# A change to a kernel

A Trainium2 kernel in raw Bass. Each change is traced through the code before it is run; then its result is given, and at the end why.

## The inputs

From the reference program:

~~~python
D_MODEL = 1024
BATCH = 1
SEQ = 1024
DEPTH = 2
DEC_BATCH = 8
DEC_SEQ = 4
PAST_LEN = 8192
PAGE_SIZE = 128
MIX_W = D_MODEL
N_MIXERS = 4
BRANCH_W = MIX_W // N_MIXERS
S5_CH = 16
S5_GROUPS = BRANCH_W // S5_CH
S5_STATE = 64
HGRN_HEADS = 4
HGRN_DK = 64
HGRN_DV = BRANCH_W // HGRN_HEADS
MLSTM_HEADS = 4
MLSTM_DH = BRANCH_W // MLSTM_HEADS
RET_HEADS = 4
RET_DK = 32
RET_DV = BRANCH_W // RET_HEADS
ROPE_BASE = 10000.0
CHUNK = 64
EPS = 1e-6
LOGI_PAD = -1e30
PROJ_SIZES = (
    BRANCH_W, BRANCH_W,
    HGRN_HEADS * HGRN_DK, HGRN_HEADS * HGRN_DK, BRANCH_W, BRANCH_W,
    BRANCH_W, BRANCH_W, BRANCH_W, BRANCH_W, MLSTM_HEADS, MLSTM_HEADS, BRANCH_W,
    RET_HEADS * RET_DK, RET_HEADS * RET_DK, BRANCH_W, BRANCH_W,
)
D_IN = sum(PROJ_SIZES)
kernel_name = 'hymba_style_s5_hgrn2_mlstm_retnet_step'
~~~

The reference program's inputs, by name, type and shape:

~~~text
x_prompt: float32 [1, 1024, 1024]
x_sample: float32 [8, 4, 1024]
state_s5_re: float32 [2, 8, 16, 64]
state_s5_im: float32 [2, 8, 16, 64]
state_hgrn: float32 [2, 8, 4, 64, 64]
state_mlstm_C: float32 [2, 8, 4, 64, 64]
state_mlstm_n: float32 [2, 8, 4, 64]
state_mlstm_m: float32 [2, 8, 4]
state_ret: float32 [2, 8, 4, 32, 64]
norm_w: float32 [2, 1024]
w_in: float32 [2, 1024, 3592]
w_out: float32 [2, 1024, 1024]
final_norm_w: float32 [1024]
s5_lambda_re: float32 [2, 16, 64]
s5_lambda_im: float32 [2, 16, 64]
s5_B_re: float32 [2, 16, 64, 16]
s5_B_im: float32 [2, 16, 64, 16]
s5_C_re: float32 [2, 16, 16, 64]
s5_C_im: float32 [2, 16, 16, 64]
s5_D: float32 [2, 256]
s5_log_dt: float32 [2, 16]
s5_w_glu: float32 [2, 256, 256]
hgrn_lb_logits: float32 [2, 256]
mlstm_b_i: float32 [2, 4]
mlstm_b_f: float32 [2, 4]
~~~

## The kernel

This version passes the check below. Parts that the changes do not touch are left out, as marked.

~~~python
from contextlib import ExitStack
import numpy as np
import concourse.bass as bass
from concourse import mybir
F32 = mybir.dt.float32
F32R = mybir.dt.float32r
U8 = mybir.dt.uint8
ALU = mybir.AluOpType
ACT = mybir.ActivationFunctionType
AX = mybir.AxisListType.X
P = 128
D = 1024
KT = D // P
SEQ, DEPTH, NB, DSEQ = 1024, 2, 8, 4
PAST = 8192
HALF = SEQ // 2
TS = NB * DSEQ
W = HALF + TS
WP = HALF + P
CH = 128
NCH = HALF // CH
WC = 264
# ... lines 23 to 33 left out
BLOCK = {b[0]: b for b in BLOCKS}
# ... lines 35 to 39 left out
    def inc(self, key):
        assert key in self.value and key not in self.fired, (self.name, key)
        self.fired.add(key)
        return self.sem, self.unit
    def at(self, key):
        return self.sem, self.value[key]
class Chain:
    def __init__(self, nc, ctx, name):
        self.sem, self.n = ctx.enter_context(nc.semaphore(name)), 0
    def inc(self):
        self.n += 1
        return self.sem, 1
    def now(self):
        return self.sem, self.n
class Bank:
    def __init__(self, nc, ctx, name, uses, tensor):
        self.t = tensor
        self.full = Signal(nc, ctx, name + "_full", uses)
        self.free = Signal(nc, ctx, name + "_free", uses)
    def claim(self, pe, key):
        i = self.full.keys.index(key)
        if i:
            pe.wait_ge(*self.free.at(self.full.keys[i - 1]))
def pieces_of_block(n, name):
    odd = n % 2
    kinds = ([(j, m) for j in range(2) for m in range(1 + odd)] if BLOCK[name][3] == "ch"
             else [(t,) for t in range(NCH + odd)])
    return [(n, name) + k for k in kinds]
def weave(a, b):
# ... lines 69 to 75 stand in the diff
        return out
    a, b = groups(a), groups(b)
    out, i, j = [], 0, 0
    while i < len(a) or j < len(b):
        if j >= len(b) or (i < len(a) and i * len(b) <= j * len(a)):
            out += a[i]
            i += 1
        else:
            out += b[j]
            j += 1
    return out
def long_piece(k):
    return BLOCK[k[1]][3] == "ch" and k[0] % 2 == 0
def make_plan(parts):
    passes = range(2 * DEPTH)
    def project(n, br, after=None):
# ... lines 92 to 102 left out
    def mix(n, br):
        if br not in parts:
            return []
        cs, out = range(NCH + n % 2), []
        if br == "hg":
            out += [((br, n, 0), x) for x in ("A0", "AX", "A1")]
            for c in cs:
                more = c + 1 in cs
                out += [((br, n, c), "B0")]
                out += [((br, n, c + 1), "A0")] * more
                out += [((br, n, c), "P")]
                out += [((br, n, c + 1), "AX")] * more
                out += [((br, n, c), "Q")]
                out += [((br, n, c - 1), "D")] * (c > 0)
                out += [((br, n, c), "I")] * (c == NCH)
                out += [((br, n, c), "C")]
                out += [((br, n, c + 1), "A1")] * more
                out += [((br, n, c), "N")]
                out += [((br, n, c), "S")] * (c == NCH)
            out += [((br, n, cs[-1]), "D")]
            return out
        for c in cs:
            out.append(((br, n, c), "B0"))
            if c:
                out.append(((br, n, c - 1), "D"))
            out += [((br, n, c), "I")] * (c == NCH)
            out += [((br, n, c), "C"), ((br, n, c), "N")]
            out += [((br, n, c), "S")] * (c == NCH)
        return out + [((br, n, cs[-1]), "D")]
    def norm(n):
        return [(("norm", n), t) for t in range(NCH + n % 2)]
    def outs(n):
        return [(("out", n), (n, b, t)) for b in range(4) for t in range(NCH + n % 2)]
    def s5set(l):
        return [(("s5set", l), x) for x in ("e", "v", "w", "s")] if "s5" in parts else []
    def s5(n, stages):
        return [(("s5", n), x) for x in stages] if "s5" in parts else []
# ... lines 140 to 144 left out
    plan = first + weave(project(0, "hg", {"hg_f": [(("hgpre", 0), None)]}), s5set(0)[:2]) + head[:k] + s5set(0)[2:]
    head = head[k:]
    filler = []
    for n in passes:
# ... lines 149 to 151 left out
        half = project(n, "s5", {"s5_x": s5(n, "u")})
        if n + 1 in passes:
            plan += weave(mix(n, "rt"), half + norm(n + 1))
            plan += weave(s5(n, "wysgz"), project(n + 1, "hg", {"hg_f": [(("hgpre", n + 1), None)]}))
# ... lines 156 to 168 stand in the diff
DLEV = [16, 8, 4, 2, 1]
DB = 32
CONST = {}
def constants():
# ... lines 173 to 192 left out
    at, cols = 0, []
    for k, a in parts.items():
        a = np.asarray(a, np.float32)
        full = np.zeros((P, a.shape[1]), np.float32)
# ... lines 197 to 209 left out
    for half in range(2):
# ... lines 211 to 218 left out
def trunk_kernel(nc, inp, out, parts=("hg", "ml", "rt", "s5")):
    plan = make_plan(parts)
    ctx = ExitStack()
    with ctx:
        def sb(name, shape, dt=F32):
            return ctx.enter_context(nc.sbuf_tensor(name, shape, dt))
        def signal(name, keys, unit=1):
            return Signal(nc, ctx, name, keys, unit)
        def tiles_of(n):
            return range(NCH + n % 2)
        def chunk_len(c):
            return CH if c < NCH else TS
        def cols(c):
            return slice(c * CH, c * CH + chunk_len(c))
        def outs_of(n):
            return [(n, b, t) for b in range(4) for t in tiles_of(n)]
        steps = list(dict.fromkeys(s for s, _ in plan))
        norm_tiles = [(s[1], t) for s in steps if s[0] == "norm" for t in tiles_of(s[1])]
        final_tiles = [("final", t) for t in range(2 * NCH + 1)]
        all_tiles = norm_tiles + final_tiles
        tslot = {k: i % 2 for i, k in enumerate(all_tiles)}
# ... lines 240 to 242 left out
        w_loads, proj_uses = [], []
        for s, part in plan:
            if s[0] == "norm":
                proj_uses += [("norm", s[1], part, g) for g in range(2)]
            elif s[0] == "proj" and part[0] == "mm":
                if part[1] == pieces_of_block(*s[1:])[0]:
                    w_loads.append(s[1:])
                proj_uses.append(part[1])
            elif s[0] == "out":
# ... lines 252 to 257 stand in the diff
        oslot = {k: i % 3 for i, k in enumerate(out_pieces)}
        last_piece = {b: [k for k in pieces if k[:2] == b][-1] for b in in_blocks}
        mixes = [s for s in steps if s[0] in ("hg", "ml", "rt")]
# ... lines 261 to 263 left out
        def mix_rows(br, n):
            if br == "hg" and n % 2:
                return [8, 9]
            return {"s5": [0, 1], "hg": [2, 3], "ml": [4, 5], "rt": [6, 7]}[br]
        def mix_order(n):
# ... lines 269 to 275 stand in the diff
                score_keys += [s + (i,) for i in range(4)]
            elif s[0] == "s5" and part == "w":
                score_keys.append(s + (0,))
                upd_keys += [s + ("w",)] * odd
# ... lines 280 to 303 left out
        psum = ctx.enter_context(nc.psum_tensor("psum", [P, 8, 512], F32))
        PB = [Bank(nc, ctx, f"proj{i}", [k for k in proj_uses if bank_of[k] == i], psum[:, i, :]) for i in range(3)]
        scores = Bank(nc, ctx, "scores", score_keys, psum[:, 3:5, :])
        outb = Bank(nc, ctx, "outb", mixes, psum[:, 5, :])
        aux = Bank(nc, ctx, "aux", aux_keys, psum[:, 6, :])
        upd = Bank(nc, ctx, "upd", upd_keys, psum[:, 7, :])
        const = sb("const", [P, inp["c_packed"].shape[1]])
        cm = sb("cm", [P, inp["c_masks"].shape[1]], U8)
        def C(name):
# ... lines 313 to 327 stand in the diff
        mv = sb("mv", [P, 4, 2])
        rs = sb("rs", [P, 4])
        ST = sb("ST", [P, 4, CH])
        STs = sb("STs", [TS, 4, TS])
# ... lines 332 to 341 left out
        hq2 = sb("hq2", [P, 2, 2 * W])
        D32 = sb("D32", [P, 4, DB])
# ... lines 344 to 348 left out
        class Carve:
            def __init__(self, name, size):
                self.t, self.at, self.size, self.name = sb(name, [P, size]), 0, size, name
            def take(self, *shape, rows=P):
# ... lines 353 to 362 left out
        R1.at = 0
        hq, hk, hcum = R1.take(2 * W), R1.take(2 * W), R1.take(2 * W)
        hv, hgate = R1.take(5, 256), R1.take(5, 256)
        at = R1.at
        E = R1.take(10, 2 * CH)
        R1.at = at
        hf, hu = R1.take(2 * W), R1.take(2 * W)
        R1.at = 0
        rq, rk = R1.take(4, W), R1.take(W)
        rv, rgate = R1.take(5, 256), R1.take(5, 256)
        at = R1.at
        rtab, rtmp = R1.take(4, W), R1.take(2, HALF)
        R1.at = at
        xt, normw = R1.take(2, D), R1.take(D)
# ... lines 377 to 380 left out
        G_, SP_, M_, WK_, A_ = range(5)
        R2.at = 0
# ... lines 383 to 385 left out
        at = R2.at
        ct = [R2.take(8 * 9 * 16) for _ in range(2)]
        R2.at = at
        cWT = R2.take(8, 2, P)
        cK = cW.rearrange("p r q s c -> p (r q s c)")[0:16, :].rearrange("p (g x) -> p g x", g=16)
        R2.at = 0
        ux, U = R2.take(2, W), R2.take(16, 72)
        sG = R2.take(2, 8, 64)
        at = R2.at
        sX, sE = R2.take(2, 8, 65), R2.take(2, 8, 64)
        R2.at = at
        yT = R2.take(2, W)
        R2.at = at + 8 * 65 * 2 + 1024
        sMx = R2.take(16 * P)
        sWT, sT = sMx.rearrange("p (q r x) -> p q r x", q=8, r=2), sMx.rearrange("p (g x) -> p g x", g=16)
        at = R2.at
        sV = R2.take(2, 8, P)
        R2.at = at
        stmp = [R2.take(8, 64) for _ in range(2)]
        R2.at = at
        yg = R2.take(2, W)
        R2.at = at + 2048
# ... lines 408 to 416 left out
        s5c = sb("s5c", [P, DEPTH, 3, 8])
        s5v = sb("s5v", [P, 26, 16])
        s5i = sb("s5i", [P, 16], mybir.dt.int32)
        s5x = sb("s5x", [P, 2, 8])
# ... lines 421 to 427 left out
        yd = nc.dram_tensor("yd", (256, W), F32, kind="Internal").ap()
        vexp = [QE.rearrange("p l a t -> p (l a t)")[0:TS, 768 + 512 * i:1280 + 512 * i] for i in range(2)]
# ... lines 430 to 435 stand in the diff
            if n >= 2:
                return x_rows(x1, n, t)
            return x_rows(inp["x_prompt"][0], n, t) if t < NCH else inp["x_sample"].rearrange("b s d -> (b s) d")
        const_in = signal("const_in", ["packed"], 16)
        small_in = signal("small_in", ["masks", "b_i", "b_f"], 16)
        row_in = signal("row_in", ["re", "im", "dt", "lb", "D"], 16)
# ... lines 442 to 453 stand in the diff
        th_keys = [k for k in pieces if BLOCK[k[1]][4] == "av"]
        th_done = signal("th_done", th_keys)
        xo_in = [signal(f"xo_in{s}", [k for k in out_pieces if oslot[k] == s], 16) for s in range(3)]
        xo_sum = signal("xo_sum", out_pieces)
        xo_out = [signal(f"xo_out{s}", [k for k in out_pieces if oslot[k] == s], 16) for s in range(3)]
        rot_done = signal("rot_done", range(2 * DEPTH))
        ml_clear = signal("ml_clear", range(2 * DEPTH))
        tab_in = signal("tab_in", range(2 * DEPTH), 16)
        pool_done = Chain(nc, ctx, "pool_done")
        act_done = Chain(nc, ctx, "act_done")
        dve_done = Chain(nc, ctx, "dve_done")
# ... lines 465 to 489 left out
        m_out = signal("m_out", [(l, i) for l in range(DEPTH) for i in range(2)], 16)
        ss_in = signal("ss_in", [m + (i,) for m in samples for i in range(ss_parts[m[0]])], 16)
        ss_new = signal("ss_new", samples)
        ss_out = signal("ss_out", [m + (i,) for m in samples for i in range(ss_parts[m[0]])], 16)
        last_prompt = [m for m in mixes if m[1] % 2 and m[2] == NCH - 1]
        ps_parts = {"hg": 4, "ml": 8, "rt": 1}
        ps_out = signal("ps_out", [m + (i,) for m in last_prompt for i in range(ps_parts[m[0]])], 16)
# ... lines 497 to 505 left out
        s5_in = {i: signal(f"s5_in_{i}", s5n, 16) for i in ("E", "W", "G", "T", "V", "Y")}
# ... lines 507 to 516 left out
        s5_dve = signal("s5_dve", [s + (i,) for s in s5n for i in ("skip", "cube", "gelu", "mixed")])
        s5_out = signal("s5_out", [s + (i, b) for s in s5n if s[1] % 2 for i in range(2) for b in "dp"], 16)
# ... lines 519 to 524 left out
        def before(keys, key, back=1):
            i = keys.index(key)
            return keys[i - back] if i >= back else None
# ... lines 528 to 542 left out
        def by_chunk(buf, j, at, ln, rows=slice(0, P)):
# ... lines 544 to 551 left out
        def weight_columns(k):
# ... lines 553 to 556 left out
            return inp["w_in"][l][:, c0:c0 + width], width
        @block.sync
        def _(sp):
# ... lines 560 to 566 stand in the diff
                if prev is not None:
                    if prev in final_tiles:
# ... lines 569 to 579 stand in the diff
            sp.dma_start(dt_pairs, inp["s5_log_dt"].rearrange("l (q a) -> (l q) a", a=2)).then_inc(*row_in.inc("dt"))
            sp.dma_start(param_rows[0:16, 0, :], inp["s5_lambda_re"].rearrange("l (q a) p -> (l q) (a p)", a=2)).then_inc(*row_in.inc("re"))
            sp.dma_start(param_rows[0:16, 1, :], inp["s5_lambda_im"].rearrange("l (q a) p -> (l q) (a p)", a=2)).then_inc(*row_in.inc("im"))
            sp.dma_start(param_rows[0:4, 3, :], inp["hgrn_lb_logits"].rearrange("l (j p) -> (l j) p", p=P)).then_inc(*row_in.inc("lb"))
            sp.dma_start(param_rows[0:4, 4, :], inp["s5_D"].rearrange("l (j p) -> (l j) p", p=P)).then_inc(*row_in.inc("D"))
            sp.dma_start(const[:, :], inp["c_packed"]).then_inc(*const_in.inc("packed"))
            load_x((0, 0))
            sp.dma_start(cm_wide, inp["c_masks"]).then_inc(*small_in.inc("masks"))
            sp.dma_start(gb[:, 0:2], inp["mlstm_b_i"].rearrange("l h -> h l")).then_inc(*small_in.inc("b_i"))
            sp.dma_start(gb[:, 2:4], inp["mlstm_b_f"].rearrange("l h -> h l")).then_inc(*small_in.inc("b_f"))
            norm_weights(0)
            load_x((0, 1))
            for k in w_loads[:2]:
                src, width = weight_columns(k)
# ... lines 594 to 597 left out
            for s, part in plan:
# ... lines 599 to 694 left out
                elif s[0] == "proj" and part == ("mm", pieces_of_block(*s[1:])[0]):
                    n = s[1]
                    if s[2] == "ml_ifg" and n % 2:
                        if n // 2:
                            sp.wait_ge(*pre_dve.at(("mlpre", n - 2, 0)))
                        sp.dma_start(m0[:, :], inp["state_mlstm_m"][n // 2].rearrange("b h -> h b")).then_inc(*m_in.inc(n // 2))
                    if s[2] == "rt_qk":
                        m = [m for m in hg_mixes if m[1] == n]
                        if m:
                            sp.wait_ge(*y_done.at(m[-1]))
# ... lines 705 to 710 stand in the diff
                    sp.dma_start(out["d_mlstm_m"][l].rearrange("b h -> h b"),
                                 rows[:, M_, HALF + DSEQ - 1:W:DSEQ]).then_inc(*m_out.inc((l, 0)))
                    sp.dma_start(out["p_mlstm_m"][l].rearrange("b h -> h b"), rows[:, M_, HALF - 1:HALF]).then_inc(*m_out.inc((l, 1)))
                elif s in samples and part in ("B0", "D"):
                    l = s[1] // 2
                    i = samples.index(s)
                    if i and part == "B0":
                        prev = samples[i - 1]
                        sp.wait_ge(*ss_out.at(prev + (ss_parts[prev[0]] - 1,)))
# ... lines 720 to 753 left out
                elif s[0] == "out":
# ... lines 755 to 758 left out
                    if prev is not None:
                        sp.wait_ge(*xo_out[slot].at(prev))
                    c = slice(k[1] * 256, (k[1] + 1) * 256)
                    sp.dma_start(xo[0:chunk_len(k[2]), slot, :], x_src(n, k[2])[:, c]).then_inc(*xo_in[slot].inc(k))
                    for kk in ([ks[i - 2]] if i >= 2 else []) + (ks[-2:] if i == len(ks) - 1 else []):
                        sp.wait_ge(*xo_sum.at(kk))
# ... lines 765 to 790 stand in the diff
            blocks = list(in_blocks)
            def split_low():
                b = blocks.pop(0)
                prev = before(in_blocks, b, 2)
                if prev is not None:
                    pool.wait_ge(*PB[bank_of[last_piece[prev]]].full.at(last_piece[prev]))
                pool.wait_ge(*whi_done.at(b))
                width = BLOCK[b[1]][2]
                for g in range(4):
                    ks = slice(2 * g, 2 * g + 2)
                    nc.gpsimd.tensor_tensor(wlo[:, hslot[b], ks, 0:width], wraw[:, wslot[b], ks, 0:width],
                                            whi[:, hslot[b], ks, 0:width].bitcast(F32), ALU.subtract).then_inc(*wlo_done.inc(b + (g,)))
# ... lines 803 to 808 stand in the diff
            for s, part in plan:
                if s[0] == "norm":
                    if part == 0:
# ... lines 812 to 819 left out
                    nc.gpsimd.tensor_scalar(rs[0:T, :], mv[0:T, :, 1], EPS if s[0] == "rt" else 4 * EPS, 4.0,
                                            ALU.add, ALU.mult).then_inc(*pool_done.inc())
# ... lines 822 to 826 left out
        def _(act):
            act.wait_ge(*pool_setup.at("all"))
            blocks = list(in_blocks)
            def split_high():
# ... lines 831 to 836 left out
                nc.scalar.activation(whi[:, hslot[b], :, 0:width], wraw[:, wslot[b], :, 0:width], ACT.Copy).then_inc(*whi_done.inc(b))
            loads = list(w_loads[2:])
            def load_until(i):
                while loads and len(w_loads) - len(loads) <= i:
                    k = loads.pop(0)
                    prev = before(w_loads, k, 2)
                    if prev[1] == "wo":
                        act.wait_ge(*PB[bank_of[(prev[0], prev[2], tiles_of(prev[0])[-1])]].full.at((prev[0], prev[2], tiles_of(prev[0])[-1])))
                    else:
                        act.wait_ge(*whi_done.at(prev))
                        act.wait_ge(*wlo_done.at(prev + (3,)))
# ... lines 848 to 858 stand in the diff
                                     accum_out=ssq[0:r, tslot[k]:tslot[k] + 1]).then_inc(*ssq_done.inc(k))
            act.wait_ge(*row_in.at("D"))
            nc.scalar.activation(param_rows[0:16, 2, :].rearrange("p (a x) -> p a x", a=2), dt_pairs.rearrange("p (a o) -> p a o", o=1).broadcast_to([16, 2, 64]),
# ... lines 862 to 864 left out
            nc.scalar.activation(s5v[:, 0:3, :], aux.t[:, 0:48].rearrange("p (k x) -> p k x", k=3), ACT.Copy).then_inc(*params.inc("s5"))
            nc.scalar.activation(s5d[:, :, :], aux.t[:, 52:56].rearrange("p (l j) -> p l j", l=DEPTH), ACT.Copy).then_inc(*params.inc("D"))
            act.wait_ge(*params.at("D"))
# ... lines 868 to 872 left out
            def take_piece(k):
                n, name = k[:2]
                bank = PB[bank_of[k]]
# ... lines 876 to 917 left out
                elif name == "s5_x":
                    hi = min(at + ln, HALF)
                    parts_ = [(at, hi, 8, 0)] + [(HALF, W, DSEQ, HALF)] * (at + ln > HALF)
                    for a, e, tau, base in parts_:
                        size = HALF if base == 0 else TS
                        dst = ux[:, k[2], base:base + size].rearrange("p (t b) -> p t b", t=tau)[:, :, (a - base) // tau:(e - base) // tau]
# ... lines 924 to 927 left out
            for s, part in plan:
                if s[0] == "norm":
# ... lines 930 to 939 left out
                    for g in range(2):
                        u = ("norm", n, t, g)
                        act.wait_ge(*PB[bank_of[u]].full.at(u))
# ... lines 943 to 945 left out
                if s[0] == "proj" and part == ("mm", pieces_of_block(*s[1:])[0]):
                    load_until(w_loads.index(s[1:]) + 1)
                if split_after(s, part):
# ... lines 949 to 954 stand in the diff
                    take_piece(part[1])
                elif s[0] == "s5set" and part == "p2":
# ... lines 957 to 961 left out
                    act.wait_ge(*act_done.now())
                    nc.scalar.activation(cs, ph, ACT.Sin, scale=-0.5, bias=C("halfpi")).then_inc(*vec_act.inc("sin"))
                elif s[0] == "s5set" and part == "e":
                    l = s[1]
                    act.wait_ge(*aux.full.at(s + ("C",)))
                    for ri in range(2):
                        for f in range(2):
                            for a in range(2):
                                src = aux.t[64 * a:64 * a + 64, (2 * ri + f) * P:(2 * ri + f + 1) * P].rearrange("p (q a c) -> p q a c", q=4, a=2)[:, :, a, :]
# ... lines 971 to 973 left out
                elif s[0] == "s5set" and part == "w":
# ... lines 975 to 979 left out
                    for r in range(2):
                        act.wait_ge(*scores.full.at(s + (2 + r,)))
                        for a in range(2):
                            dst = cK.rearrange("p (q a) x -> p q a x", a=2)[:, 4 * r:4 * r + 4, a, :]
# ... lines 984 to 1133 left out
                elif s in mixes and part == "D":
                    br, n, c = s
                    T = chunk_len(c)
                    mk_ = s + ("mixed",)
                    act.wait_ge(*aux.full.at(mk_))
                    nc.scalar.activation(mixT[:, mix_rows(br, n)[0]:mix_rows(br, n)[1] + 1, cols(c)],
                                         aux.t[:, 0:256].rearrange("p (j t) -> p j t", j=2)[:, :, 0:T], ACT.Copy).then_inc(*aux.free.inc(mk_))
                elif s[0] == "final":
                    square_sum(("final", part))
        @block.vector
        def _(dve):
            keep_phase = []
            def settle():
                dve.wait_ge(*dve_done.now())
# ... lines 1148 to 1152 left out
            nc.vector.tensor_tensor(lb[:, 4:6], lb[:, 0:2], mx, ALU.subtract).then_inc(*dve_done.inc())
            nc.vector.tensor_tensor(lb[:, 6:8], lb[:, 2:4], mx, ALU.subtract).then_inc(*lb_done.inc("diff"))
# ... lines 1155 to 1161 left out
            nc.vector.tensor_copy(cm[:, :], cm_wide).then_inc(*dve_done.inc())
            nc.vector.tensor_tensor(lb[:, 0:2], lb[:, 6:8], mx, ALU.mult).then_inc(*dve_done.inc())
            nc.vector.tensor_tensor(lb[:, 2:4], lb[:, 4:6], mx, ALU.mult).then_inc(*lb_done.inc("all"))
# ... lines 1165 to 1172 stand in the diff
                n, name = k[:2]
                bank = PB[bank_of[k]]
                ps, at, ln = piece_psum(k)
# ... lines 1176 to 1178 left out
                if kind == "av":
# ... lines 1180 to 1188 left out
                    if name == "s5_g":
                        v, dst = th[:, i, 0:ln], mixT[:, k[2], at:at + ln]
                    else:
                        v, dst = th[0:ln, i, 0:256], gate_of[name[:2]][0:ln, at, :]
# ... lines 1193 to 1217 left out
            for s, part in plan:
# ... lines 1219 to 1253 left out
                    def tt(o, a, b, op):
                        nc.vector.tensor_tensor(o, a, b, op).then_inc(*dve_done.inc())
# ... lines 1256 to 1407 left out
                elif s[0] == "s5" and part == "u":
# ... lines 1409 to 1412 left out
                    k = last_piece[(n, "s5_x")]
                    dve.wait_ge(*PB[bank_of[k]].full.at(k))
                    mls = [m for m in mixes if m[0] == "ml" and m[1] == n]
# ... lines 1416 to 1422 stand in the diff
                        nc.vector.tensor_tensor(o, a, b, op).then_inc(*(inc or dve_done.inc()))
                    if not odd:
                        if n:
                            dve.wait_ge(*s5_out.at(("s5", n - 1, 1, "p")))
                        nc.vector.memset(s5x[:, :, :], 0.0).then_inc(*dve_done.inc())
# ... lines 1428 to 1451 stand in the diff
                    settle()
                    tt(sX[:, 0, :, 1:65], t, u, ALU.add)
# ... lines 1454 to 1459 left out
                    nc.vector.tensor_copy(s5x[:, :, :], sX[:, :, :, 64]).then_inc(*dve_done.inc())
# ... lines 1461 to 1704 left out
                elif s in mixes and part == "N":
# ... lines 1706 to 1737 left out
                    else:
                        src = outb.t[0:T, 0:256].rearrange("p (h v) -> p h v", h=4)
# ... lines 1740 to 1766 left out
                    nc.vector.tensor_tensor(yf, yf, rs[0:T, :].rearrange("p (h o) -> p h o", o=1).broadcast_to([T, 4, 64]), ALU.mult).then_inc(*y_done.inc(s))
                elif s[0] == "out":
                    k = part
                    r, sl = chunk_len(k[2]), oslot[k]
# ... lines 1771 to 1779 stand in the diff
        @block.tensor
        def _(pe):
            pe.wait_ge(*const_in.at("packed"))
# ... lines 1783 to 1787 left out
            for s, part in plan:
                if s[0] == "norm":
                    for t in [part]:
                        r = chunk_len(t)
                        pe.wait_ge(*h_done.at((s[1], t)))
                        for g in range(2):
                            u = ("norm", s[1], t, g)
                            bank = PB[bank_of[u]]
# ... lines 1796 to 1800 left out
                elif s[0] == "proj" and part[0] in ("mm", "mm2"):
                    b, n = s[1:], s[1]
                    pe.wait_ge(*whi_done.at(b))
                    sl = hslot[b]
                    for k in [part[1]]:
                        bank = PB[bank_of[k]]
# ... lines 1807 to 2025 left out
                            mm = nc.tensor.matmul(scores.t[p0:p0 + dk, 0 if br == "rt" else h // 2, :], kT[0:T, h * dk:(h + 1) * dk], vexp[h % 2],
                                                  start=True, stop=True)
# ... lines 2028 to 2047 left out
                        mm = nc.tensor.matmul(o, stt[0:T, h, 0:T], v(h), start=br == "ml", stop=True)
# ... lines 2049 to 2077 left out
                elif s in mixes and part == "D":
                    br, n, c = s
                    T = chunk_len(c)
                    pe.wait_ge(*y_done.at(s))
                    xk = s + ("mixed",)
                    aux.claim(pe, xk)
# ... lines 2084 to 2089 stand in the diff
                        if s5n:
                            pe.wait_ge(*s5_dve.at(("s5", n, "mixed")))
                        done = [k for k in aux_keys if k[0] not in ("s5set", "params") and k[1] <= n]
                        if done:
                            pe.wait_ge(*aux.free.at(done[-1]))
                    b = (n, "wo", k[1])
                    if k[2] == 0:
                        pe.wait_ge(*wr_in[wslot[b]].at(b))
                    bank = PB[bank_of[k]]
# ... lines 2099 to 2104 stand in the diff
OUTPUTS = {
    "y_prompt": (1, SEQ, D), "y_sample": (NB, DSEQ, D),
    "p_s5_re": (DEPTH, 1, 16, 64), "p_s5_im": (DEPTH, 1, 16, 64), "p_hgrn": (DEPTH, 1, 4, 64, 64),
# ... lines 2108 to 2113 left out
def kernel(**inputs):
# ... lines 2115 to 2120 left out
    inp = {k: nc.dram_tensor("in_" + k, a.shape, mybir.dt.from_np(a.dtype), kind="ExternalInput").ap() for k, a in arrays.items()}
# ... lines 2122 to 2125 left out
~~~

## The check

Each version is built for the chip and then run in the instruction-level simulator with its race detector on. The run must end, and the outputs must be finite and agree with the reference within bounds. A version can fail by a data race, a semaphore race, a deadlock, NaN or inf, wrong values, a read of memory that it has not written, or a refusal by the build. The simulator fills memory that was never written with NaN and refuses most reads of bytes that still belong to an earlier tile.

## Change 1, to the kernel above

~~~diff
--- before.py
+++ after.py
@@ -69,7 +69,7 @@
     def groups(steps):
         out = []
         for x in steps:
-            if out and (x[1] in ("A0", "AX", "A1", "P", "Q", "N", "u", "store") or x[1] is None or isinstance(x[1], tuple) and x[1][0] == "take"):
+            if out and (x[0][0] == "final" or x[1] in ("A0", "AX", "A1", "P", "Q", "N", "u", "store") or x[1] is None or isinstance(x[1], tuple) and x[1][0] == "take"):
                 out[-1].append(x)
             else:
                 out.append([x])
@@ -156,13 +156,20 @@
             head = mix(n + 1, "hg")
             filler = weave(outs(n), s5set(1)) if n == 0 else outs(n)
         else:
-            last, o = [(("final",), t) for t in range(2 * NCH + 1)], outs(n)
-            k = 3 * (NCH + 1)
-            tail = o[k:k + 2]
+            done = [(("final",), t) for t in range(2 * NCH + 1)]
+            a = [(("last",), (0,) + k) for k in LAST_ORDER]
+            m = mix(n, "rt")
+            k = m.index((("rt", n, NCH), "I")) if m else 0
+            early = []
+            for i in range(6):
+                early += done[i:i + 1] * (i < NCH) + a[i:i + 1]
+            plan += weave(m[:k], half + early)
+            plan += s5(n, "w") + a[6:9] + s5(n, ["w2"]) + a[9:12] + s5(n, ["w3"]) + a[12:15] + m[k:k + 1] + s5(n, "ys") + m[k + 1:] + a[15:17]
+            plan += s5(n, "g") + a[17:18] + s5(n, "z") + a[18:]
             for t in range(NCH + 1):
-                tail += o[k + 2 + t:k + 3 + t] + last[NCH + t:NCH + t + 1]
-            plan += weave(mix(n, "rt"), half + s5(n, "wys")) + s5(n, "gz") + weave(o[:k], last[:NCH]) + tail
+                plan += [(("last",), (1, b, t)) for b in range(4)] + done[NCH + t:NCH + t + 1]
     return plan
+LAST_ORDER = [(b, t) for b in (0, 1) for t in range(3)] + [(b, t) for b in (0, 1) for t in (3, 4)] + [(b, t) for b in (2, 3) for t in range(NCH + 1)]
 LEVELS = [64, 32, 16, 8, 4, 2, 1]
 NL = len(LEVELS)
 SLEV = [2, 1]
@@ -252,6 +259,10 @@
                 if part[2] == 0:
                     w_loads.append((s[1], "wo", part[1]))
                 proj_uses.append(part)
+            elif s[0] == "last":
+                if part[0] == 0 and part[1] < 2 and part[2] == 0:
+                    w_loads.append((2 * DEPTH - 1, "wo", part[1]))
+                proj_uses.append(s + part)
         bank_of = {k: i % 3 for i, k in enumerate(proj_uses)}
         wslot = {k: i % 2 for i, k in enumerate(w_loads)}
         hslot = {k: i % 2 for i, k in enumerate(in_blocks)}
@@ -269,7 +280,7 @@
             return [k for br in ("s5", "hg", "ml", "rt") for k in mix_rows(br, n)]
         score_keys, upd_keys, aux_keys = [], [], [("params", -1)]
         for s, part in plan:
-            odd = s[0] != "final" and s[1] % 2
+            odd = s[0] not in ("final", "last") and s[1] % 2
             if s[0] == "s5set" and part == "e":
                 aux_keys.append(s + ("C",))
             elif s[0] == "s5set" and part == "w":
@@ -313,15 +324,20 @@
             at, rows, width = CONST[name]
             return const[0:rows, at:at + width]
         ident = C("ident")
+        with nc.sbuf_tensor("tail_x", [P, 2 * D], F32) as tail_x:
+            pass
         hhi = sb("hhi", [P, KT, W], F32R)
         hlo = sb("hlo", [P, KT, W], F32R)
         wraw = sb("wraw", [P, 2, KT, WC])
+        with nc.sbuf_tensor("tail_w", [P, 2, KT, WC], F32) as tail_w:
+            pass
         whi = sb("whi", [P, 2, KT, WC], F32R)
         wlo = sb("wlo", [P, 2, KT, WC], F32R)
         mixT = sb("mixT", [P, 10, W])
         xo = sb("xo", [P, 3, 256])
         th = sb("th", [P, 2, 512])
         ssq = sb("ssq", [P, 2])
+        ssq_rest = sb("ssq_rest", [P, 2])
         rstd = sb("rstd", [P, 2])
         epow = sb("epow", [P, 4])
         stats = sb("stats", [P, 4, 6])
@@ -430,6 +446,17 @@
         gate_of = {"hg": hgate, "rt": rgate, "ml": mgate}
         x1 = nc.dram_tensor("x1", (SEQ + TS, D), F32, kind="Internal").ap()
         x2 = nc.dram_tensor("x2", (SEQ + TS, D), F32, kind="Internal").ap()
+        LAST = 2 * DEPTH - 1
+        tail_rows = {NCH - 1 + i: tail_x[:, i * D:(i + 1) * D].rearrange("p (a x) -> p a x", a=2) for i in range(2)}
+        for i in range(2):
+            tail_rows[i] = hq2.rearrange("p a x -> p (a x)")[:, i * D:(i + 1) * D].rearrange("p (a x) -> p a x", a=2)
+        tail_rows[2] = mixT[:, 2:4, 0:HALF]
+        def tail_block(t, b):
+            return tail_rows[t][0:chunk_len(t), b // 2, b % 2 * 256:b % 2 * 256 + 256]
+        def tail_weights(b):
+            if b < 2:
+                return wraw[:, wslot[(LAST, "wo", b)], :, 0:256]
+            return tail_w[:, hslot[(LAST, ("s5_x", "s5_g")[b - 2])], :, 0:256]
         def x_rows(x, n, t):
             return x[n % 2 * HALF + t * P:n % 2 * HALF + (t + 1) * P, :] if t < NCH else x[SEQ:SEQ + TS, :]
         def x_src(n, t):
@@ -442,12 +469,16 @@
         dt_rows = signal("dt_rows", ["wide"])
         params = signal("params", ["lb", "s5", "D"])
         nw_in = signal("nw_in", [s[1] for s in steps if s[0] == "norm"] + ["final"], 16)
-        xt_in = [signal(f"xt_in{s}", [k for k in all_tiles if tslot[k] == s], 16) for s in range(2)]
+        xt_in = [signal(f"xt_in{s}", [k for k in norm_tiles + final_tiles[:NCH] if tslot[k] == s], 16) for s in range(2)]
         ssq_done = signal("ssq_done", all_tiles)
         rstd_done = signal("rstd_done", all_tiles)
-        h_done = signal("h_done", all_tiles)
+        h_done = signal("h_done", norm_tiles + final_tiles[:NCH])
+        tail_in = signal("tail_in", range(NCH + 1), 16)
+        tail_w_in = signal("tail_w_in", (2, 3), 16)
+        tail_done = signal("tail_done", [(t, a) for t in range(NCH + 1) for a in range(2)])
+        tail_out = signal("tail_out", [(t, a) for t in range(NCH + 1) for a in range(2)], 16)
         hhi_done = signal("hhi_done", [k + (g,) for k in norm_tiles for g in range(2)])
-        y_out = [signal(f"y_out{s}", [k for k in final_tiles if tslot[k] == s], 16) for s in range(2)]
+        y_out = [signal(f"y_out{s}", [k for k in final_tiles[:NCH] if tslot[k] == s], 16) for s in range(2)]
         wr_in = [signal(f"wr_in{s}", [k for k in w_loads if wslot[k] == s], 16) for s in range(2)]
         whi_done = signal("whi_done", in_blocks)
         wlo_done = signal("wlo_done", [b + (g,) for b in in_blocks for g in range(4)])
@@ -560,7 +591,7 @@
             def load_x(k):
                 n, t = k
                 if k in final_tiles:
-                    src = x_rows(x2, 1, NCH) if t == 2 * NCH else x_rows(x2, t // NCH, t % NCH)
+                    src = x_rows(x2, 0, t)
                 else:
                     src = x_src(n, t)
                 prev = before(all_tiles, k, 2)
@@ -569,11 +600,13 @@
                         sp.wait_ge(*y_out[tslot[prev]].at(prev))
                     else:
                         sp.wait_ge(*PB[bank_of[("norm",) + prev + (1,)]].full.at(("norm",) + prev + (1,)))
-                sp.dma_start(xt[0:P if t != (NCH if n != "final" else 2 * NCH) else TS, tslot[k], :], src).then_inc(*xt_in[tslot[k]].inc(k))
+                sp.dma_start(xt[0:chunk_len(t), tslot[k], :], src).then_inc(*xt_in[tslot[k]].inc(k))
             def stored(n):
                 for s in range(3):
                     ks = [k for k in out_pieces if k[0] <= n and oslot[k] == s]
                     sp.wait_ge(*xo_out[s].at(ks[-1]))
+            def tail_load(t):
+                sp.dma_start(tail_rows[t][0:chunk_len(t)], x_src(LAST, t).rearrange("p (a x) -> p a x", a=2)).then_inc(*tail_in.inc(t))
             def norm_weights(n):
                 src = inp["final_norm_w"] if n == "final" else inp["norm_w"][n // 2]
                 sp.dma_start(normw[:, :], src.rearrange("(o d) -> o d", o=1).broadcast_to([P, D])).then_inc(*nw_in.inc(n))
@@ -705,6 +738,11 @@
                         else:
                             sp.wait_ge(*PB[bank_of[("norm", n, tiles_of(n)[-1], 1)]].full.at(("norm", n, tiles_of(n)[-1], 1)))
                         sp.dma_start(rtab, inp["c_rot"][n % 2].rearrange("p (k w) -> p k w", k=4)).then_inc(*tab_in.inc(n))
+                        if n == LAST:
+                            k = outs_of(n - 1)[-1]
+                            sp.wait_ge(*PB[bank_of[k]].full.at(k))
+                            for t in range(NCH - 1):
+                                tail_load(t)
                 elif s[0] == "mlpre" and part == "store" and s[1] % 2:
                     l = s[1] // 2
                     sp.wait_ge(*pre_dve.at(s + (0,)))
@@ -765,26 +803,34 @@
                         sp.dma_start(x_rows(x1 if n < 2 else x2, n, kk[2])[:, kk[1] * 256:(kk[1] + 1) * 256],
                                      xo[0:chunk_len(kk[2]), oslot[kk], :]).then_inc(*xo_out[oslot[kk]].inc(kk))
                 elif s[0] == "final":
-                    k = ("final", part)
                     if part == 0:
-                        stored(2 * DEPTH - 2)
+                        sp.wait_ge(*rot_done.at(LAST))
+                        stored(LAST - 1)
                         norm_weights("final")
-                    for b in range(4) if part >= NCH else ():
-                        kk = (2 * DEPTH - 1, b, part - NCH)
-                        sp.wait_ge(*xo_out[oslot[kk]].at(kk))
-                    load_x(k)
-                    for t in ([part - 1] if part else []) + ([part] if part == 2 * NCH else []):
+                    if part < NCH:
+                        load_x(("final", part))
+                    for t in ([part - 1] if 0 < part < NCH else []) + ([part] if part == NCH - 1 else []):
                         kk = ("final", t)
                         sp.wait_ge(*h_done.at(kk))
-                        dst = (out["y_sample"].rearrange("b s d -> (b s) d") if t == 2 * NCH
-                               else out["y_prompt"][0, t * P:(t + 1) * P, :])
-                        sp.dma_start(dst, xt[0:TS if t == 2 * NCH else P, tslot[kk], :]).then_inc(*y_out[tslot[kk]].inc(kk))
-            for sgl in [*y_out, ss_out, ps_out, m_out, s5_out]:
+                        sp.dma_start(out["y_prompt"][0, t * P:(t + 1) * P, :], xt[:, tslot[kk], :]).then_inc(*y_out[tslot[kk]].inc(kk))
+                    for a in range(2) if part >= NCH else ():
+                        t = part - NCH
+                        dst = out["y_prompt"][0, part * P:(part + 1) * P, :] if t < NCH else out["y_sample"].rearrange("b s d -> (b s) d")
+                        sp.wait_ge(*tail_done.at((t, a)))
+                        sp.dma_start(dst[:, a * HALF:(a + 1) * HALF], tail_rows[t][0:chunk_len(t), a, :]).then_inc(*tail_out.inc((t, a)))
+                elif s[0] == "last" and part == (0,) + LAST_ORDER[0]:
+                    k = last_piece[(LAST, "s5_g")]
+                    sp.wait_ge(*PB[bank_of[k]].full.at(k))
+                    tail_load(NCH - 1)
+                    tail_load(NCH)
+                    for b in (2, 3):
+                        sp.dma_start(tail_weights(b), inp["w_out"][LAST // 2][:, b * 256:(b + 1) * 256].rearrange("(k p) c -> p k c", p=P)).then_inc(*tail_w_in.inc(b))
+            for sgl in [*y_out, tail_out, ss_out, ps_out, m_out, s5_out]:
                 if sgl.fired:
                     sp.wait_ge(*sgl.at(sgl.keys[-1]))
         @block.gpsimd
         def _(pool):
-            for v, x in ((epow[:, :], -0.5), (ST[:, :, :], 0.0), (STs[:, :, :], 0.0), (ssq[:, :], 0.0), (mixT[:, :, :], 0.0), (hq2[:, :, :], 0.0), (D32[:, :, :], 0.0)):
+            for v, x in ((epow[:, :], -0.5), (ST[:, :, :], 0.0), (STs[:, :, :], 0.0), (ssq[:, :], 0.0), (ssq_rest[:, :], 0.0), (mixT[:, :, :], 0.0), (hq2[:, :, :], 0.0), (D32[:, :, :], 0.0)):
                 nc.gpsimd.memset(v, x).then_inc(*pool_done.inc())
             pool.wait_ge(*pool_done.now())
             nc.gpsimd.memset(small[:, :], 0.0).then_inc(*pool_setup.inc("all"))
@@ -803,6 +849,9 @@
             def power(k):
                 s = tslot[k]
                 pool.wait_ge(*ssq_done.at(k))
+                if k in final_tiles[NCH:]:
+                    nc.gpsimd.tensor_tensor(ssq[:, s:s + 1], ssq[:, s:s + 1], ssq_rest[:, s:s + 1], ALU.add).then_inc(*pool_done.inc())
+                    pool.wait_ge(*pool_done.now())
                 nc.gpsimd.tensor_scalar(rstd[:, s:s + 1], ssq[:, s:s + 1], 1.0 / D, EPS, ALU.mult, ALU.add).then_inc(*pool_done.inc())
                 pool.wait_ge(*pool_done.now())
                 nc.gpsimd.tensor_tensor(rstd[:, s:s + 1], rstd[:, s:s + 1], epow[:, 0:1], ALU.pow).then_inc(*rstd_done.inc(k))
@@ -848,11 +897,23 @@
                     src, width = weight_columns(k)
                     nc.scalar.dma_start(wraw[:, wslot[k], :, 0:width], src.rearrange("(k p) c -> p k c", p=P)).then_inc(*wr_in[wslot[k]].inc(k))
             def square_sum(k):
-                act.wait_ge(*xt_in[tslot[k]].at(k))
+                tail = k in final_tiles[NCH:]
                 prev = before(all_tiles, k, 2)
                 if prev is not None:
                     act.wait_ge(*rstd_done.at(prev))
-                r = P if k[1] != (NCH if k[0] != "final" else 2 * NCH) else TS
+                if tail:
+                    t, sl = k[1] - NCH, tslot[k]
+                    r = chunk_len(t)
+                    act.wait_ge(*ssq_done.at(before(all_tiles, k)))
+                    for a in range(2):
+                        for b in (2 * a, 2 * a + 1):
+                            u = ("last", 1, b, t)
+                            act.wait_ge(*PB[bank_of[u]].free.at(u))
+                        nc.scalar.activation(th[0:r, a, :], tail_rows[t][0:r, a, :], ACT.Square,
+                                             accum_out=(ssq_rest if a else ssq)[0:r, sl:sl + 1]).then_inc(*(ssq_done.inc(k) if a else act_done.inc()))
+                    return
+                act.wait_ge(*xt_in[tslot[k]].at(k))
+                r = chunk_len(k[1])
                 if before(all_tiles, k):
                     act.wait_ge(*ssq_done.at(before(all_tiles, k)))
                 nc.scalar.activation(th[0:r, :, :].rearrange("p a b -> p (a b)"), xt[0:r, tslot[k], :], ACT.Square,
@@ -949,6 +1010,8 @@
                     split_high()
                 if s[0] == "proj" and part == ("mm", pieces_of_block(*s[1:])[0]):
                     load_until(w_loads.index(s[1:]) + 2)
+                if s[0] == "last" and part[0] == 0 and part[1] < 2 and part[2] == 0:
+                    load_until(w_loads.index((LAST, "wo", part[1])) + 1)
                 if s[0] == "out" and part[2] == 0:
                     load_until(w_loads.index((s[1], "wo", part[1])) + 1)
                 if s[0] == "proj" and part[0] == "take":
@@ -1165,8 +1228,15 @@
             dve.wait_ge(*lb_done.at("all"))
             def scale_rows(k):
                 sl = tslot[k]
-                r = P if k[1] != (NCH if k[0] != "final" else 2 * NCH) else TS
                 dve.wait_ge(*rstd_done.at(k))
+                if k in final_tiles[NCH:]:
+                    t = k[1] - NCH
+                    r = chunk_len(t)
+                    for a in range(2):
+                        v = tail_rows[t][0:r, a, :]
+                        nc.vector.scalar_tensor_tensor(v, v, rstd[0:r, sl:sl + 1], normw[0:r, a * HALF:(a + 1) * HALF], ALU.mult, ALU.mult).then_inc(*tail_done.inc((t, a)))
+                    return
+                r = chunk_len(k[1])
                 nc.vector.scalar_tensor_tensor(xt[0:r, sl, :], xt[0:r, sl, :], rstd[0:r, sl:sl + 1], normw[0:r, :],
                                                ALU.mult, ALU.mult).then_inc(*h_done.inc(k))
             def take_piece(k):
@@ -1416,7 +1486,7 @@
                     if mls:
                         dve.wait_ge(*aux.full.at(mls[-1] + ("mixed",)))
                     nc.vector.memset(U[64:128, :, 64:72], 0.0).then_inc(*s5_clear.inc(s))
-                elif s[0] == "s5" and part == "w":
+                elif s[0] == "s5" and part in ("w", "w2", "w3"):
                     n, l = s[1], s[1] // 2
                     odd = n % 2
                     def tt(o, a, b, op, inc=None):
@@ -1428,24 +1498,30 @@
                     wr, wi = (scores.t[:, i, :].rearrange("p (q b) -> p q b", q=8) for i in range(2))
                     Er, Ei = sE[:, 0], sE[:, 1]
                     t, u = stmp
-                    dve.wait_ge(*s5_in["E"].at(s))
-                    dve.wait_ge(*scores.full.at(s + (0,)))
-                    tt(t, Er, wr, ALU.mult)
-                    tt(u, Ei, wi, ALU.mult)
-                    settle()
-                    tt(sG[:, 0], t, u, ALU.subtract)
-                    settle()
-                    tt(t, Er, wi, ALU.mult)
-                    tt(u, Ei, wr, ALU.mult, scores.free.inc(s + (0,)))
-                    settle()
-                    dve.wait_ge(*scores.free.at(s + (0,)))
-                    tt(sG[:, 1], t, u, ALU.add)
-                    settle()
-                    for i in range(2):
-                        for q in range(8):
-                            nc.vector.tensor_tensor_scan(sG[:, i, q, :], s5c[:, l, 2, q:q + 1].broadcast_to([P, 64]), sG[:, i, q, :],
-                                                         s5x[:, i, q:q + 1], ALU.mult, ALU.add).then_inc(*dve_done.inc())
-                    nc.vector.tensor_copy(sX[:, :, :, 0], s5x[:, :, :]).then_inc(*dve_done.inc())
+                    if part == "w":
+                        dve.wait_ge(*s5_in["E"].at(s))
+                        dve.wait_ge(*scores.full.at(s + (0,)))
+                        tt(t, Er, wr, ALU.mult)
+                        tt(u, Ei, wi, ALU.mult)
+                        settle()
+                        tt(sG[:, 0], t, u, ALU.subtract)
+                        settle()
+                        tt(t, Er, wi, ALU.mult)
+                        tt(u, Ei, wr, ALU.mult, scores.free.inc(s + (0,)))
+                        settle()
+                        dve.wait_ge(*scores.free.at(s + (0,)))
+                        tt(sG[:, 1], t, u, ALU.add)
+                        if n == LAST:
+                            continue
+                    if part != "w3":
+                        settle()
+                        for i in range(2):
+                            for q in range(8):
+                                nc.vector.tensor_tensor_scan(sG[:, i, q, :], s5c[:, l, 2, q:q + 1].broadcast_to([P, 64]), sG[:, i, q, :],
+                                                             s5x[:, i, q:q + 1], ALU.mult, ALU.add).then_inc(*dve_done.inc())
+                        nc.vector.tensor_copy(sX[:, :, :, 0], s5x[:, :, :]).then_inc(*dve_done.inc())
+                        if n == LAST:
+                            continue
                     settle()
                     tt(t, Er, sG[:, 0], ALU.mult)
                     tt(u, Ei, sG[:, 1], ALU.mult)
@@ -1771,9 +1847,26 @@
                     bank = PB[bank_of[k]]
                     dve.wait_ge(*xo_in[sl].at(k))
                     dve.wait_ge(*bank.full.at(k))
-                    nc.vector.tensor_tensor(xo[0:r, sl, :], xo[0:r, sl, :], bank.t[0:r, 0:256], ALU.add).then_inc(*bank.free.inc(k))
+                    for g in range(4 if r == TS else 1):
+                        w = 64 if r == TS else 256
+                        v = xo[0:r, sl, g * w:(g + 1) * w]
+                        nc.vector.tensor_tensor(v, v, bank.t[g * r:g * r + r, 0:w], ALU.add).then_inc(*(bank.free.inc(k) if g == 3 or r != TS else dve_done.inc()))
                     dve.wait_ge(*bank.free.at(k))
                     nc.vector.memset(small[0:1, 58:59], 0.0).then_inc(*xo_sum.inc(k))
+                elif s[0] == "last":
+                    h, b, t = part
+                    r = chunk_len(t)
+                    bank = PB[bank_of[s + part]]
+                    dve.wait_ge(*bank.full.at(s + part))
+                    if h:
+                        u = s + (0, b, t)
+                        dve.wait_ge(*PB[bank_of[u]].free.at(u))
+                    else:
+                        dve.wait_ge(*tail_in.at(t))
+                    for g in range(4 if t == NCH else 1):
+                        w = 64 if t == NCH else 256
+                        v = tail_block(t, b)[:, g * w:(g + 1) * w]
+                        nc.vector.tensor_tensor(v, v, bank.t[g * r:g * r + r, 0:w], ALU.add).then_inc(*(bank.free.inc(s + part) if g == 3 or t < NCH else dve_done.inc()))
                 elif s[0] == "final":
                     dve.wait_ge(*nw_in.at("final"))
                     scale_rows(("final", part))
@@ -2084,6 +2177,25 @@
                     for j in range(2):
                         mm = nc.tensor.transpose(aux.t[:, j * P:j * P + T], y[0:T, 2 * j:2 * j + 2, :], ident[0:T, 0:T])
                     mm.then_inc(*aux.full.inc(xk))
+                elif s[0] == "last":
+                    h, b, t = part
+                    if part == (0,) + LAST_ORDER[0]:
+                        pe.wait_ge(*aux.free.at([k for k in aux_keys if k[0] == "ml" and k[-1] == "mixed"][-1]))
+                    if part == (1, 0, 0):
+                        pe.wait_ge(*s5_dve.at(("s5", LAST, "mixed")))
+                        pe.wait_ge(*aux.free.at([k for k in aux_keys if k[0] == "rt" and k[-1] == "mixed"][-1]))
+                    if h == 0:
+                        pe.wait_ge(*(wr_in[wslot[(LAST, "wo", b)]].at((LAST, "wo", b)) if b < 2 else tail_w_in.at(b)))
+                    bank = PB[bank_of[s + part]]
+                    bank.claim(pe, s + part)
+                    r, wo = chunk_len(t), tail_weights(b)
+                    kts = (6, 7, 0, 1) if h else (2, 3, 4, 5)
+                    for kt in kts:
+                        x = mixT[:, mix_order(LAST)[kt], cols(t)]
+                        for g in range(4 if t == NCH else 1):
+                            w = 64 if t == NCH else 256
+                            mm = nc.tensor.matmul(bank.t[r * g:r * g + r, 0:w], x, wo[:, kt, g * w:(g + 1) * w], start=kt == kts[0], stop=kt == kts[-1])
+                    mm.then_inc(*bank.full.inc(s + part))
                 elif s[0] == "out":
                     n, k = s[1], part
                     if k == outs_of(n)[0]:
@@ -2099,6 +2211,11 @@
                     bank.claim(pe, k)
                     r = chunk_len(k[2])
                     for kt, row in enumerate(mix_order(n)):
+                        if r == TS:
+                            for g in range(4):
+                                mm = nc.tensor.matmul(bank.t[TS * g:TS * g + TS, 0:64], mixT[:, row, k[2] * P:k[2] * P + r], wraw[:, wslot[b], kt, 64 * g:64 * g + 64],
+                                                      start=kt == 0, stop=kt == 7)
+                            continue
                         mm = nc.tensor.matmul(bank.t[0:r, 0:256], mixT[:, row, k[2] * P:k[2] * P + r], wraw[:, wslot[b], kt, 0:256],
                                               start=kt == 0, stop=kt == 7)
                     mm.then_inc(*bank.full.inc(k))
~~~

### Trace

1. Hunks in diff order.
 - `weave`: "final" steps join the previous group.
 - `make_plan`: the last pass gets `("last",)` steps in two halves (h=0, h=1), finals 0..3 move early, and s5 "w" splits into "w", "w2", "w3".
 - `w_loads`/`proj_uses`: "wo" 0 and 1 and the keys `("last",h,b,t)`.
 - `odd`: excludes "last".
 - Buffers: `tail_x` and `tail_w` are opened and closed at once; `ssq_rest` is new.
 - `tail_rows`, `tail_block`, `tail_weights`: views on `hq2`, `mixT` rows 2..3, `tail_x`, `wraw`, `tail_w`.
 - Signals: `tail_in`, `tail_w_in`, `tail_done`, `tail_out`; `xt_in`, `h_done`, `y_out` shortened.
 - SP: `load_x`, `tail_load`, loads at `rt_qk`, stores at "final", loads at the first "last".
 - Pool: memset of `ssq_rest` and an add in `power`.
 - ACT: tail branch of `square_sum`, `load_until`.
 - DVE: `scale_rows`, s5 split, quadrant adds for "out" and "last".
 - PE: "last" matmuls, four column tiles for 32-row "out".

2. Plan sizes. `LAST_ORDER` has 6+4+10 = 20 entries, and `a[0:6]`, 6:9, 9:12, 12:15, 15:17, 17:18, 18: cover all 20 once. The second half visits 5 tiles × 4 blocks, each followed by `done[4+t]`. Every first-half key precedes its second-half key.

3. Aliases. `tail_x` takes 2·1024·4 = 8192 bytes and closes; `hhi`, 8·544·4 = 17408 bytes, then takes that start, so rows 3 and 4 lie in `hhi`. SP waits on `last_piece[(LAST, "s5_g")]` full before loading them. `tail_w` has the shape of `whi` and lands on it; the same wait covers the matmuls that read it. That s5_g is the last block rests on lines left out, but the order named in `tail_weights` agrees.

4. `hq2` and `mixT`. `hq2` holds 2176 floats a partition and the views use 2048. The load follows `y_done` of the last hg mix of pass 3. `mixT` rows 2..3 serve hg in even passes only (`return [8, 9]` for odd). Their last reader is outs(2), and SP waits for the `full` of `outs_of(n - 1)[-1]`. Closed as far as printed.

5. Matmul quadrants. For t=4, r=32, outputs are `bank.t[32g:32g+32, 0:64]`, g=0..3. Does `start=` of one group clear another? By the Trainium skill's PSUM page `first_mm` clears bank × the quadrants written, and each g owns one quadrant, so the groups are independent. The DVE adds have one PSUM input each and legal 32-aligned starts.

6. First-half operands. kts 2,3,4,5 index rows 8,9,4,5 (hg, ml), behind the aux free of the last ml "mixed". kts 6,7,0,1 are rt and s5, behind `s5_dve` "mixed" and the rt aux free. Closed.

7. s5 split. For n=3, "w" leaves `sG` unsettled, but "w2" opens with `settle()`, and so does "w3" after the copy to `sX`. The `s5x` memset is only for even n. The inserted "last" adds touch none of `sG`, `sX`, `stmp`. No fault.

8. Finals on ACT. `square_sum(("final",0))` writes both halves of `th`, glued behind the final s5_g take. DVE reads `v = th[:, i, 0:ln]` for that piece. The waits are `xt_in`, `rstd_done` and `ssq_done` of pass-3 norm tiles, and none names that DVE read. SP's chain for the load (`rot_done`, `stored(LAST - 1)`) does not name it either. Is there a wait at the end of ACT's take? Those lines are left out, so this remains a possible data race.

9. Tail norm. ACT writes `ssq` for a=0 and `ssq_rest` for a=1, signals at a=1; Pool adds after `ssq_done`. `ssq_rest` is memset first over all 128 partitions. Reuse of the slot waits on `rstd_done` two tiles back. Closed.

10. Tail loads and their semaphore. `tail_in = signal("tail_in", range(NCH + 1), 16)` is one semaphore with values 16, 32, 48, 64, 80. At rt_qk SP runs
 `for t in range(NCH - 1): tail_load(t)`,
 which starts three DMAs (t=0,1,2) back to back, each adding 16, with no wait between them. DVE later waits `dve.wait_ge(*tail_in.at(t))`: 16 for t=0, 32 for t=1, 48 for t=2.
 Can 16 be reached without load 0? The Trainium skill's DMA page says each participating SDMA engine posts its own +1, completion is not FIFO per issuing engine, and two in-flight DMAs sharing one semaphore can satisfy the earlier wait from the later one's increments. With 128 partitions k=16 for each, so for example 10 increments of load 0 and 6 of load 1 make 16 while part of `tail_rows[0]` is missing.
 Does anything make DVE know all three landed first? Before its t=0 add it waits on `bank.full`, whose matmul waits on `wr_in` and aux. None of these names `tail_in`, and SP never waits on it.

11. The same at the first "last". `tail_load(3)` and `tail_load(4)` go out together on `tail_in`, and the waits are 64 and 80. The two weight loads share `tail_w_in`, values 16 and 32, and go out together, while PE waits 16 for b=2. Elsewhere the `xt`, `xo` and `wraw` loads are split by slot (`xt_in{s}`, `xo_in{s}`, `wr_in{s}`), and `row_in` is seen waited on at its last key "D". The new signals do not follow this.

12. Stores. `tail_out` is waited on only at its last key, 160, which needs every increment. SP's `tail_done` waits follow single DVE increments. No cycle appears: DVE's final t comes before SP's wait for it, and the PE claims follow use order. SBUF grows by the small `ssq_rest`.

13. Weighing. Step 10 seems not to depend on the schedule: the wait for 16 on `tail_in` may be met by increments of different DMAs, and step 11 repeats it for the weights. The `th` overlap of step 8 depends on lines left out and comes later than the loads at rt_qk. The forecast is a semaphore race on `tail_in`, with a data race as the second reading.

Verdict before the run: it fails with a semaphore race (chance of passing: 17 in 100).

### Result

The version failed with a data race.

~~~text
RaceCondition: Single-core race (core 0)
WRITE(th) without proper synchronization with prior op READ(th) which is DVE instruction #2376, but this WRITE is only synchronized with DVE instructions through #2375.
Prior Instruction I-7725 : DVE TensorScalarPtr wait:S[th_done]>=77 out=[dt.float32@mixT_set+544:[[5440, 128], [1, 256]]] in=[dt.float32@th_set:[[1024, 128], [1, 256]], 1, dt.float32@psum_set+1024:[[4096, 128], [1, 256]]] op0=AluOpType.add reverse0=False op1=AluOpType.mult reverse1=False apply_transpose=False is_tensor_scalar_addr=False is_scalar_tensor_tensor=True is_tensor_tensor_scan=False negate_second_output=False  update:S[proj2_free]++1
Current Instruction I-3468 : ACT Activation wait:S[ssq_done]>=18 out=[dt.float32@th_set:[[1024, 128], [1, 1024]], dt.float32@ssq_set:[[2, 128], [1, 1]]] in=[dt.float32@r1_set+5280:[[8480, 128], [1, 1024]], 0, 1, 0] func=ActivationFunctionType.Square  update:S[ssq_done]++1
~~~

## Trying a fix

Step 8 found it: ACT's `Square` (I-3468, after `ssq_done` 18) overwrites `th` while DVE #2376 (I-7725, `th_done` 77) may read; ACT is ordered only through #2375. Final 0 needs the last `th_keys` frees. Steps 10 and 11's DMA counts are changed too.

~~~diff
--- before.py
+++ after.py
@@ -822,4 +822,5 @@
                     k = last_piece[(LAST, "s5_g")]
                     sp.wait_ge(*PB[bank_of[k]].full.at(k))
+                    sp.wait_ge(*tail_in.at(NCH - 2))
                     tail_load(NCH - 1)
                     tail_load(NCH)
@@ -1203,4 +1204,7 @@
                                          aux.t[:, 0:256].rearrange("p (j t) -> p j t", j=2)[:, :, 0:T], ACT.Copy).then_inc(*aux.free.inc(mk_))
                 elif s[0] == "final":
+                    if part == 0:
+                        for kk in th_keys[-2:]:
+                            act.wait_ge(*PB[bank_of[kk]].free.at(kk))
                     square_sum(("final", part))
         @block.vector
@@ -1863,5 +1867,5 @@
                         dve.wait_ge(*PB[bank_of[u]].free.at(u))
                     else:
-                        dve.wait_ge(*tail_in.at(t))
+                        dve.wait_ge(*tail_in.at(NCH - 2 if t < NCH - 1 else NCH))
                     for g in range(4 if t == NCH else 1):
                         w = 64 if t == NCH else 256
@@ -2186,5 +2190,5 @@
                         pe.wait_ge(*aux.free.at([k for k in aux_keys if k[0] == "rt" and k[-1] == "mixed"][-1]))
                     if h == 0:
-                        pe.wait_ge(*(wr_in[wslot[(LAST, "wo", b)]].at((LAST, "wo", b)) if b < 2 else tail_w_in.at(b)))
+                        pe.wait_ge(*(wr_in[wslot[(LAST, "wo", b)]].at((LAST, "wo", b)) if b < 2 else tail_w_in.at(3)))
                     bank = PB[bank_of[s + part]]
                     bank.claim(pe, s + part)
~~~

DVE's read of `th` carries the bank's free increment, so waiting for the last two frees orders both halves before the first final `Square`. The takes precede it in the plan, so no cycle is expected. The tail loads are awaited as batches of 48 and 80, SP separates the batches, and both weight loads are awaited at 32; no semaphore is added. The main risk is another race hidden in aliased buffers or left-out lines. Chance of passing: 70 in 100.

The patched version passed the check.

The run confirms that the patched version passes the check; it was not run on a chip. The `free` waits cure the fault. The `tail_in` and `tail_w_in` hunks were not tested alone, so the runs do not prove their need. They order more than each use needs: the first add waits for three loads, and block 2's matmuls wait for block 3's weights. A semaphore per load would let each use wait for its own load alone. That `th_keys[-2:]` covers both slots rests on left-out lines.

## Why change 1 failed

A write over a scratch buffer needs a wait on an increment fired by the other engine's last read of it, or by something ordered after that read. The rule comes from the message. The Trainium skill's architecture overview likewise calls unsynchronised engine access a real hazard, so a chip could gate `mixT` with squares (not run).

Before, finals followed `s5(n, "gz")` and all of rt, whose "D" makes ACT wait on `aux.full`, hence on DVE's `y_done`. That likely gave the order.

The trace in hindsight. Step 8 held the real write and the real reading line but left it as "this remains a possible data race", and step 13 put it second. It looked at the last s5_g piece; the message names the piece before it (row 1 from column 0, `th` slot 0), since an odd pass has two pieces a row. For the last piece the doubt could have been narrowed: DVE reads a piece only after `th_done`, which ACT's own take likely fires (that line is left out), so no wait ahead of that increment can cover DVE's read of that piece; only a wait after it could. For the piece before it, the message shows that the last take's waits do not cover the read either.

Step 13 also drew the wrong order from a true remark. The loads at rt_qk are indeed issued before the `th` overlap, but `early` puts `done[0]` before `a[0]`, and the first DVE wait on `tail_in`, where the forecast fault would act, belongs to `a[0]`.

The hazard of steps 10 and 11 is sound as a rule where nothing has made the waiter know all the loads landed first, and the later load's increments are ordered neither after the wait nor after the increments that it counts. The failing run named another fault, and the patched version changes the counts together with `th`. The two runs therefore do not show whether this check would have objected to the counts.

To carry over. When a plan change moves a step that uses a scratch buffer next to a new neighbour, list the other engine's last reads of every slot of that buffer and find the wait that covers each. A wait that a producer makes before it signals its data cannot cover the consumer's read of that data.
